# Two-layer attention trunk: chunked relative-bias attention, then forgetting attention

A Trainium2 kernel in Tile, and a series of changes to it. Each change is traced through the code, then its result is given.

Weights stream in blocks of two 128-row slices: `sp` loads a `raw` tile, ScalarE and VectorE split it into `hi` and `lo`, and `mm3` accumulates three PE products per slice in PSUM. While a `unit` runs its 8 or 16 batches, `drive` advances a side generator that performs the attention of a two-head group, the transposition of `xin`, the forget gate or, at first, the splitting of `x_t`. `turn` transposes a tile by 32×32 VectorE blocks into `Y` and sixteen small DMA copies into `Z`. Most attention tiles live in the `att` pool with one slot per tag, so a tag's next tile waits until every access to the previous one is done. Dependencies follow the order in which the generators place reads and writes, and the framework adds the semaphores.

## The reference

~~~python
import jax, jax.numpy as jnp
from jax import lax
import numpy as np
D_MODEL = 2048
BATCH = 1
SEQ = 256
DEPTH = 2
CHUNK = 64
EXPAND = 2
D_INNER = EXPAND * D_MODEL
HEAD_DIM = 128
N_HEADS = D_INNER // HEAD_DIM
N_LEFT_CHUNKS = 8
BAND = (N_LEFT_CHUNKS + 1) * CHUNK
REL_CLIP = 256
N_REL = 2 * REL_CLIP + 1
Q_BLOCK = 128
N_A_LAYERS = DEPTH // 2
N_B_LAYERS = DEPTH - N_A_LAYERS
EPS = 1e-6
NEG_INF = -1e30
kernel_name = "yoco_chunked_relbias_forgetting_attn"
def rms_norm(x, g):
    xf = x.astype(jnp.float32)
    y = xf * lax.rsqrt(jnp.mean(xf * xf, axis=-1, keepdims=True) + EPS)
    return (y * g.astype(jnp.float32)).astype(x.dtype)
def split_heads(t):
    return t.reshape(t.shape[0], t.shape[1], N_HEADS, HEAD_DIM)
def chunked_relbias_attention(q, k, v, rel_bias):
    b, s = q.shape[0], q.shape[1]
    n_chunks = s // CHUNK
    pad = N_LEFT_CHUNKS * CHUNK
    k_pad = jnp.pad(k, ((0, 0), (pad, 0), (0, 0), (0, 0)))
    v_pad = jnp.pad(v, ((0, 0), (pad, 0), (0, 0), (0, 0)))
    qi = jnp.arange(CHUNK)[:, None]
    kj = jnp.arange(BAND)[None, :]
    rel_idx = jnp.clip(pad + qi - kj, -REL_CLIP, REL_CLIP) + REL_CLIP
    bias = rel_bias.astype(jnp.float32)[:, rel_idx]
    scale = HEAD_DIM ** -0.5
    band_pos = jnp.arange(BAND)
    def one_chunk(c):
        start = c * CHUNK
        q_c = lax.dynamic_slice_in_dim(q, start, CHUNK, axis=1)
        k_c = lax.dynamic_slice_in_dim(k_pad, start, BAND, axis=1)
        v_c = lax.dynamic_slice_in_dim(v_pad, start, BAND, axis=1)
        sc = jnp.einsum('bqhd,bkhd->bhqk', q_c, k_c).astype(jnp.float32) * scale + bias
        valid = (start + band_pos) >= pad
        sc = jnp.where(valid[None, None, None, :], sc, NEG_INF)
        p = jax.nn.softmax(sc, axis=-1).astype(v.dtype)
        return jnp.einsum('bhqk,bkhd->bqhd', p, v_c)
    out = lax.map(one_chunk, jnp.arange(n_chunks))
    return jnp.moveaxis(out, 0, 1).reshape(b, s, N_HEADS, HEAD_DIM)
def forgetting_attention(q, k, v, cum_logf_h):
    s = q.shape[1]
    scale = HEAD_DIM ** -0.5
    outs = []
    for i in range(s // Q_BLOCK):
        q0 = i * Q_BLOCK
        end = q0 + Q_BLOCK
        q_b = q[:, q0:end]
        k_b = k[:, :end]
        v_b = v[:, :end]
        sc = jnp.einsum('bqhd,bkhd->bhqk', q_b, k_b).astype(jnp.float32) * scale
        decay = cum_logf_h[:, :, q0:end, None] - cum_logf_h[:, :, None, :end]
        causal = (q0 + jnp.arange(Q_BLOCK))[:, None] >= jnp.arange(end)[None, :]
        sc = jnp.where(causal[None, None], sc + decay, NEG_INF)
        p = jax.nn.softmax(sc, axis=-1).astype(v.dtype)
        outs.append(jnp.einsum('bhqk,bkhd->bqhd', p, v_b))
    return jnp.concatenate(outs, axis=1)
def setup_inputs(seed: int = 0) -> dict:
    key = jax.random.key(seed)
    ks = jax.random.split(key, 16)
    f32 = jnp.float32
    d_scale = D_MODEL ** -0.5
    out_scale = 0.5 * D_INNER ** -0.5
    x = jax.random.normal(ks[0], (BATCH, SEQ, D_MODEL), f32)
    a_norm = 1.0 + 0.02 * jax.random.normal(ks[1], (N_A_LAYERS, D_MODEL), f32)
    a_w_in = d_scale * jax.random.normal(ks[2], (N_A_LAYERS, D_MODEL, 4 * D_INNER), f32)
    a_rel_bias = 0.1 * jax.random.normal(ks[3], (N_A_LAYERS, N_HEADS, N_REL), f32)
    a_w_out = out_scale * jax.random.normal(ks[4], (N_A_LAYERS, D_INNER, D_MODEL), f32)
    kv_norm = 1.0 + 0.02 * jax.random.normal(ks[5], (D_MODEL,), f32)
    kv_w = d_scale * jax.random.normal(ks[6], (D_MODEL, 2 * D_INNER), f32)
    f_w = d_scale * jax.random.normal(ks[7], (D_MODEL, N_HEADS), f32)
    f_b = jnp.linspace(1.0, 5.0, N_HEADS, dtype=f32) + 0.1 * jax.random.normal(ks[8], (N_HEADS,), f32)
    b_norm = 1.0 + 0.02 * jax.random.normal(ks[9], (N_B_LAYERS, D_MODEL), f32)
    b_w_in = d_scale * jax.random.normal(ks[10], (N_B_LAYERS, D_MODEL, 2 * D_INNER), f32)
    b_w_out = out_scale * jax.random.normal(ks[11], (N_B_LAYERS, D_INNER, D_MODEL), f32)
    final_norm = 1.0 + 0.02 * jax.random.normal(ks[12], (D_MODEL,), f32)
    return {"x": x, "a_norm": a_norm, "a_w_in": a_w_in, "a_rel_bias": a_rel_bias,
            "a_w_out": a_w_out, "kv_norm": kv_norm, "kv_w": kv_w, "f_w": f_w,
            "f_b": f_b, "b_norm": b_norm, "b_w_in": b_w_in, "b_w_out": b_w_out,
            "final_norm": final_norm}
def reference(x, a_norm, a_w_in, a_rel_bias, a_w_out, kv_norm, kv_w, f_w, f_b,
              b_norm, b_w_in, b_w_out, final_norm):
    b, s, _ = x.shape
    k_sh = v_sh = cum_logf_h = None
    for layer in range(DEPTH):
        if layer < N_A_LAYERS:
            h = rms_norm(x, a_norm[layer])
            q, k, v, g = jnp.split(h @ a_w_in[layer], 4, axis=-1)
            o = chunked_relbias_attention(split_heads(q), split_heads(k), split_heads(v),
                                          a_rel_bias[layer]).reshape(b, s, D_INNER)
            x = x + (o * jax.nn.silu(g)) @ a_w_out[layer]
        else:
            if layer == N_A_LAYERS:
                h_kv = rms_norm(x, kv_norm)
                k_s, v_s = jnp.split(h_kv @ kv_w, 2, axis=-1)
                k_sh, v_sh = split_heads(k_s), split_heads(v_s)
                logf = jax.nn.log_sigmoid((h_kv @ f_w + f_b).astype(jnp.float32))
                cum_logf_h = jnp.transpose(jnp.cumsum(logf, axis=1), (0, 2, 1))
            lb = layer - N_A_LAYERS
            h = rms_norm(x, b_norm[lb])
            q, g = jnp.split(h @ b_w_in[lb], 2, axis=-1)
            o = forgetting_attention(split_heads(q), k_sh, v_sh, cum_logf_h).reshape(b, s, D_INNER)
            x = x + (o * jax.nn.silu(g)) @ b_w_out[lb]
    return rms_norm(x, final_norm)
_drawn_inputs = setup_inputs
def setup_inputs(seed=0):
    import zlib
    import numpy as np
    out = dict(_drawn_inputs(seed))
    spreads = {}
    factors = {'a_norm': 8.0,
     'a_rel_bias': 8.0,
     'kv_norm': 8.0,
     'f_w': 2.932,
     'b_norm': 8.0,
     'final_norm': 2.903}
    for name, (base, spread) in spreads.items():
        noise = np.random.default_rng([zlib.crc32(name.encode()), seed]).standard_normal(out[name].shape)
        drawn = base * np.exp(spread * noise) if base else spread * noise
        out[name] = __import__('jax').numpy.asarray(drawn.astype(out[name].dtype))
    for name, factor in factors.items():
        out[name] = (out[name] * factor).astype(out[name].dtype)
    return out
~~~

## The kernel

This version passes the check below.

~~~python
import numpy as np
from contextlib import ExitStack
import concourse.bass as bass
import concourse.tile as tile
from concourse import mybir
from concourse.masks import make_identity
from concourse._compat import with_exitstack
F32 = mybir.dt.float32
F32R = mybir.dt.float32r
AF = mybir.ActivationFunctionType
OP = mybir.AluOpType
AX = mybir.AxisListType
P = 128
S = 256
NT = S // P
D = 2048
DI = 4096
H = 32
DH = 128
CHUNK = 64
REL = 256
NREL = 2 * REL + 1
EPS = 1e-6
NEG = -1e30
SCALE = DH ** -0.5
KD = D // P
KI = DI // P
HG = 2
NG = H // HG
GC = HG * DH
UN = 512
KB = 2
SQ = 32
NQ = P // SQ
RAW = 3
SPLIT = 4
DEPTH = 3
LATE = 8
KEPT = 5
BIG = 8
TERMS = 8
QK_STEPS = {0: 1, 6: 1, 7: 2}
PV_STEPS = {0: 1, 6: 1, 7: 2}
B1_STEPS = {0: 1, 6: 1, 7: 2}
B2_STEPS = {0: 1, 6: 1, 7: 2}
XT_STEPS = {0: 1, 5: 1, 6: 1, 7: 1, 8: 1}
LAST_STEPS = {0: 1, 5: 1, 6: 1, 7: 1, 8: 1, 12: 1, 13: 1, 14: 1}
def r32(ap):
    return ap.bitcast(F32)
@with_exitstack
def trunk(ctx, tc, x, x_t, a_norm, a_w_in, a_rel, a_w_out, kv_norm, kv_w, f_w, f_b,
          b_norm, b_w_in, b_w_out, final_norm, out):
    nc = tc.nc
    pe, act, dve, pool, sp = nc.tensor, nc.scalar, nc.vector, nc.gpsimd, nc.sync
    const = ctx.enter_context(tc.tile_pool(name="const", bufs=1))
    big = ctx.enter_context(tc.tile_pool(name="big", bufs=16))
    stream = ctx.enter_context(tc.tile_pool(name="stream", bufs=3))
    att = ctx.enter_context(tc.tile_pool(name="att", bufs=1))
    small = ctx.enter_context(tc.tile_pool(name="small", bufs=2))
    ps_acc = ctx.enter_context(tc.tile_pool(name="ps_acc", bufs=4, space=bass.MemoryType.PSUM))
    ps_at = ctx.enter_context(tc.tile_pool(name="ps_at", bufs=4, space=bass.MemoryType.PSUM))
    dram = ctx.enter_context(tc.tile_pool(name="dram", bufs=1, space=bass.MemoryType.DRAM))
    def bank(name):
        return ps_at.tile([P, 512], F32, name=name, tag="at")
    def big_tile(shape, dt, name):
        return big.tile(shape, dt, name=name, tag="big")
    xf = x.rearrange("b (t p) d -> p (b t) d", p=P)
    of = out.rearrange("b (t p) d -> p (b t) d", p=P)
    ident = const.tile([P, P], F32, name="ident")
    make_identity(nc, ident)
    gain = const.tile([P, 3 * KD], F32, name="gain")
    warm = const.tile([P, 1], F32, name="warm")
    pool.memset(warm, 0.0)
    act.activation(warm, warm, AF.Exp)
    def load_gains(norms, k0, eng):
        n = len(norms) * KD
        grow = small.tile([2 * KD, P], F32, name=f"grow{k0}", tag="grow", bufs=1)
        for i, g in enumerate(norms):
            eng.dma_start(out=grow[i * KD:(i + 1) * KD, :], in_=g.rearrange("(k p) -> k p", p=P))
        ps = bank(f"gain_ps{k0}")
        pe.transpose(ps[:, :n], grow[:n], ident[:n, :n])
        return dve.tensor_copy(gain[:, k0:k0 + n], ps[:, :n])
    gain_a = load_gains([a_norm], 0, act)
    GA, GKV, GB = 0, KD, 2 * KD
    def rstd_of(ssq, name):
        v = small.tile([P, NT], F32, name=f"v_{name}", tag="rs_v")
        dve.tensor_scalar(v, ssq, 1.0 / D, EPS, op0=OP.mult, op1=OP.add)
        sd = small.tile([P, NT], F32, name=f"sd_{name}", tag="rs_sd")
        act.activation(sd, v, AF.Sqrt)
        y = small.tile([P, NT], F32, name=f"y_{name}", tag="rs_y")
        dve.reciprocal(y, sd)
        r = const.tile([P, NT], F32, name=f"rstd_{name}")
        e = small.tile([P, NT], F32, name=f"e_{name}", tag="rs_e")
        dve.tensor_mul(e, y, y)
        dve.tensor_mul(e, e, v)
        dve.tensor_scalar(e, e, -0.5, 1.5, op0=OP.mult, op1=OP.add)
        dve.tensor_mul(r, y, e)
        hr = const.tile([P, NT], F32, name=f"half_{name}")
        dve.tensor_scalar(hr, r, 0.5, None, op0=OP.mult)
        return r, hr
    class Stat:
        def __init__(self, name, n):
            self.hi = [big_tile([P, BIG, S], F32R, name=f"{name}h{i}") for i in range(n // BIG)]
            self.lo = [big_tile([P, BIG, S], F32R, name=f"{name}l{i}") for i in range(n // BIG)]
        def h(self, k):
            return self.hi[k // BIG][:, k % BIG, :]
        def l(self, k):
            return self.lo[k // BIG][:, k % BIG, :]
    def advance(side, n=1):
        if side is not None:
            for _ in range(n):
                next(side, None)
    def finish(side):
        advance(side, 99)
    made = []
    def split_x(dst, src_ps, k, g0, like=lambda v: v):
        hi, lo = like(dst.h(k)), like(dst.l(k))
        gk = gain[:, g0 + k:g0 + k + 1]
        made.append(act.activation(hi, src_ps, AF.Copy, scale=gk))
        dve.scalar_tensor_tensor(lo, src_ps, gk, r32(hi), op0=OP.mult, op1=OP.subtract)
    def x_to_T(src, k0, outs):
        banks = []
        for c in range(0, 4, 2):
            ps = bank(f"xT_{k0 + c}")
            for i in range(2):
                for t in range(NT):
                    pe.transpose(ps[:, i * S + t * P:i * S + (t + 1) * P],
                                 src[t][:, (c + i) * P:(c + i + 1) * P], ident)
            banks.append(ps)
        for c in range(4):
            for dst, g0 in outs:
                split_x(dst, banks[c // 2][:, c % 2 * S:(c % 2 + 1) * S], k0 + c, g0)
            yield
    done = []
    def mm3(acc, lhs, k, t, hi, lo, nk):
        ts = slice(t * P, (t + 1) * P)
        pe.matmul(acc[t], lhs.h(k)[:, ts], hi, start=k == 0, stop=False)
        pe.matmul(acc[t], lhs.h(k)[:, ts], lo, start=False, stop=False)
        done.append(pe.matmul(acc[t], lhs.l(k)[:, ts], hi, start=False, stop=k == nk - 1))
    class Feed:
        def __init__(self, specs):
            self.todo = ((spec, b) for spec in specs for b in range(spec["nk"] // KB))
            self.ready = []
            self.his, self.splits = [], []
        def load(self, spec, b):
            raw = stream.tile([P, KB, UN], F32, name=f"{spec['name']}_raw{b}", tag="raw", bufs=RAW)
            sp.dma_start(out=raw, in_=spec["w"][b])
            return raw
        def begin(self):
            spec, b = next(self.todo, (None, 0))
            return spec and (spec, b, self.load(spec, b))
        def prepare(self, begun=None):
            begun = begun or self.begin()
            if not begun:
                return
            spec, b, raw = begun
            nm, h = spec["name"], b - (spec["nk"] // KB - spec["late"])
            if 0 <= h < spec["kept"]:
                both = big_tile([P, 2, KB, UN], F32R, f"{nm}_keep{b}")
                hi, lo = both[:, 0], both[:, 1]
            else:
                hi = stream.tile([P, KB, UN], F32R, name=f"{nm}_hi{b}", tag="hi", bufs=SPLIT)
                lo = stream.tile([P, KB, UN], F32R, name=f"{nm}_lo{b}", tag="lo", bufs=SPLIT)
            self.his.append(act.activation(hi, raw, AF.Copy))
            self.splits.append(dve.tensor_sub(lo, raw, r32(hi)))
            self.ready.append((hi, lo))
        def fill(self):
            while len(self.ready) <= DEPTH:
                n = len(self.ready)
                self.prepare()
                if len(self.ready) == n:
                    break
        def get(self):
            self.fill()
            return self.ready.pop(0)
    def spec(name, w, nk, late=0, kept=0):
        return dict(name=name, w=w, nk=nk, late=late, kept=kept)
    specs = []
    for g in range(NG):
        specs.append(spec(f"aqk{g}", a_w_in[2 * g], KD))
        specs.append(spec(f"avg{g}", a_w_in[2 * g + 1], KD))
    for u in range(4):
        specs.append(spec(f"ao{u}", a_w_out[u], KI))
    for g in range(NG):
        specs.append(spec(f"bkv{g}", kv_w[g], KD))
        specs.append(spec(f"bqg{g}", b_w_in[g], KD))
    for u in range(4):
        last = u == 3
        specs.append(spec(f"bo{u}", b_w_out[u], KI, LATE if last else 0, KEPT if last else 0))
    feed = Feed(specs)
    order = iter(specs)
    def unit(lhs):
        sp_ = next(order)
        nk, nb = sp_["nk"], sp_["nk"] // KB
        acc = [ps_acc.tile([P, UN], F32, name=f"{sp_['name']}_acc{t}", tag="acc") for t in range(NT)]
        held = []
        for b in range(nb):
            hi, lo = feed.get()
            hold = b >= nb - sp_["late"]
            if hold:
                held.append((b, hi, lo))
            for j in range(KB):
                for t in range(1 if hold else NT):
                    mm3(acc, lhs, b * KB + j, t, hi[:, j], lo[:, j], nk)
            yield acc
        for b, hi, lo in held:
            for j in range(KB):
                mm3(acc, lhs, b * KB + j, 1, hi[:, j], lo[:, j], nk)
    def turn(src, n, name):
        y = att.tile([P, NQ, n, SQ], F32, name=f"{name}Y", tag="Y")
        dve.transpose(y, src.rearrange("p n (j u) -> p j n u", u=SQ))
        z = att.tile([P, NQ, n, SQ], F32, name=f"{name}Z", tag="Z")
        for i in range(NQ):
            for j in range(NQ):
                pool.dma_start(out=z[j * SQ:(j + 1) * SQ, i], in_=y[i * SQ:(i + 1) * SQ, j])
        return z
    def evac_scaled(acc, c0, c1, rs, dst):
        for t in range(NT):
            act.activation(dst[:, t], acc[t][:, c0:c1], AF.Copy, scale=rs[:, t:t + 1])
    def split(srcs, tag):
        n, nt = len(srcs), srcs[0].shape[1]
        hi = att.tile([P, n, nt * P], F32R, name=f"{tag}h", tag=f"{tag}h")
        lo = att.tile([P, n, nt * P], F32R, name=f"{tag}l", tag=f"{tag}l")
        for k, src in enumerate(srcs):
            h, l = (v[:, k].rearrange("p (t i u) -> p t i u", t=nt, u=SQ) for v in (hi, lo))
            act.activation(h, src, AF.Copy)
            dve.tensor_sub(l, src, r32(h))
        return hi, lo
    def dot3(out_, a, b, stop=True):
        pe.matmul(out_, a[0], b[0], start=True, stop=False)
        pe.matmul(out_, a[0], b[1], start=False, stop=False)
        pe.matmul(out_, a[1], b[0], start=False, stop=stop)
    def attention(g, bias1, bias0, qk, vg, half, ocat):
        z = turn(qk.rearrange("p t (c d) -> p (t c) d", d=DH), NT * 2 * HG, "qk")
        qkT = z.rearrange("p i (t c) u -> p c t i u", t=NT)
        yield
        kh, kl = split([qkT[:, HG + i] for i in range(HG)], "wide")
        qh, ql = split([qkT[:, i, 1:] for i in range(HG)], "q1")
        q0 = att.tile([P, HG, P], F32, name="q0", tag="oT")
        act.activation(q0.rearrange("p h (i u) -> p h i u", u=SQ),
                       qkT[:, :HG, 0], AF.Copy)
        yield
        s1p = bank("s1p")[:, :].rearrange("p (i s) -> p i s", i=HG)
        s0p = bank("s0p")[:, :HG * P].rearrange("p (i s) -> p i s", i=HG)
        for i in range(HG):
            dot3(s1p[:, i], (qh[:, i], ql[:, i]), (kh[:, i], kl[:, i]))
        for i in range(HG):
            pe.matmul(s0p[:, i], q0[:, i], qkT[:, HG + i, 0], start=True, stop=True)
        NB = 1 + NT
        sg = att.tile([P, HG * NB + NT * HG, P], F32, name="sg", tag="R")
        sv = sg[:, :HG * NB].rearrange("p (i c) k -> p i (c k)", i=HG)
        nm = small.tile([P, NT, HG], F32, name="nm")
        sm = small.tile([P, NT, HG], F32, name="sm")
        for t, sp_, s_, bias in ((1, s1p, sv[:, :, P:], bias1), (0, s0p, sv[:, :, :P], bias0)):
            dve.scalar_tensor_tensor(s_, sp_, SCALE, bias, op0=OP.mult, op1=OP.add)
            dve.tensor_reduce(nm[:, t], s_, axis=AX.X, op=OP.max, negate=True)
            for i in range(HG):
                act.activation(s_[:, i], s_[:, i], AF.Exp, bias=nm[:, t, i:i + 1],
                               accum_out=sm[:, t, i:i + 1])
            if t:
                yield
        yield
        c = small.tile([P, NT, HG], F32, name="csc")
        dve.reciprocal(c, sm)
        dve.tensor_mul(c, c, half[:, :, None].to_broadcast([P, NT, HG]))
        (vh, vl, v1), gs = vg()
        for t in range(NT):
            for i in range(HG):
                act.activation(sg[:, HG * NB + t * HG + i], gs[:, t, i * DH:(i + 1) * DH], AF.Copy,
                               scale=c[:, t, i:i + 1])
        z = turn(sg, HG * NB + NT * HG, "sg")
        pT = z[:, :, :HG * NB].rearrange("p i (h c) u -> p h c i u", h=HG)
        gT = z[:, :, HG * NB:].rearrange("p i (t h) u -> p h t i u", t=NT)
        yield
        ph, pl = split([pT[:, i, :NT] for i in range(HG)], "wide")
        yield
        op = bank("op").rearrange("p (i s) -> p i s", i=HG)
        for i in range(HG):
            cols = slice(i * DH, (i + 1) * DH)
            dot3(op[:, i], (vh[:, cols], vl[:, cols]), (ph[:, i], pl[:, i]), False)
            pe.matmul(op[:, i, P:], v1[:, cols], pT[:, i, NT], start=False, stop=True)
        yield
        oT = att.tile([P, HG, S], F32, name="oT", tag="oT")
        for i in range(HG):
            dve.tensor_mul(*(v[:, i].rearrange("p (t i u) -> p t i u", t=NT, u=SQ) for v in (oT, op)), gT[:, i])
        h0 = g * HG
        hi = ocat.hi[h0 // BIG][:, h0 % BIG:h0 % BIG + HG, :]
        lo = ocat.lo[h0 // BIG][:, h0 % BIG:h0 % BIG + HG, :]
        act.activation(hi, oT, AF.Copy)
        dve.tensor_sub(lo, oT, r32(hi))
        yield
    def v_split(acc, c0, rs):
        hi = att.tile([P, GC], F32R, name="vh")
        lo = att.tile([P, GC], F32R, name="vl")
        v1 = att.tile([P, GC], F32, name="v1")
        src = acc[0][:, c0:c0 + GC]
        act.activation(hi, src, AF.Copy, scale=rs[:, 0:1])
        dve.scalar_tensor_tensor(lo, src, rs[:, 0:1], r32(hi), op0=OP.mult, op1=OP.subtract)
        act.activation(v1, acc[1][:, c0:c0 + GC], AF.Copy, scale=rs[:, 1:2])
        return hi, lo, v1
    def rows(n, name):
        return att.tile([P, NT, n], F32, name=name, tag="R")
    def gate_from(acc, c0, half):
        gs = att.tile([P, NT, GC], F32, name="gs")
        for t in range(NT):
            th = gs[:, t]
            act.activation(th, acc[t][:, c0:c0 + GC], AF.Tanh, scale=half[:, t:t + 1])
            dve.scalar_tensor_tensor(gs[:, t], th, 1.0, acc[t][:, c0:c0 + GC], op0=OP.add, op1=OP.mult)
        return gs
    xT = Stat("xT", KD)
    xr = [big_tile([P, BIG, S], F32, name=f"xr{i}") for i in range(KD // BIG)]
    xs = [big_tile([P, D], F32, name=f"x{t}") for t in range(NT)]
    ssq = const.tile([P, NT, 4], F32, name="ssq")
    def load_xT(k0, k1):
        sp.dma_start(out=xr[k0 // BIG][:, k0 % BIG:k0 % BIG + k1 - k0], in_=x_t[:, k0:k1])
    def split_xT(k0, k1):
        for k in range(k0, k1):
            split_x(xT, xr[k // BIG][:, k % BIG], k, GA)
    def norm_a():
        junk = att.tile([P, UN], F32, name="junk", tag="tb")
        for q in range(4):
            cs = slice(q * UN, (q + 1) * UN)
            for t in range(NT):
                dve.scalar_tensor_tensor(junk, xs[t][:, cs], 1.0, xs[t][:, cs],
                                         op0=OP.mult, op1=OP.mult, accum_out=ssq[:, t, q:q + 1])
        tot = const.tile([P, NT], F32, name="tot")
        dve.tensor_reduce(tot, ssq, axis=AX.X, op=OP.add)
        return rstd_of(tot, "a")
    def first():
        for k in range(4, KD, 2):
            split_xT(k, k + 2)
            yield
        for t in range(NT):
            sp.dma_start(out=xs[t], in_=xf[:, t])
        yield
    with tc.issue_after(gain_a.ins):
        load_xT(0, 2)
        raw0 = feed.begin()
        load_xT(2, 4)
        split_xT(0, 1)
        with tc.issue_after(made[-1].ins):
            feed.prepare(raw0)
        split_xT(1, 2)
        raw1 = feed.begin()
        load_xT(4, 8)
        split_xT(2, 4)
        feed.prepare(raw1)
        feed.prepare()
        load_xT(8, 12)
        feed.prepare()
        load_xT(12, 16)
    ahead = first()
    oA = Stat("oA", KI)
    def side_a(g, accs):
        tb = att.tile([P, HG, S], F32, name="tb", tag="tb")
        for lo_, hi_, c0 in ((0, CHUNK, CHUNK), (CHUNK, P, 0)):
            sp.dma_start(out=tb[lo_:hi_, :, c0:], in_=bass.AP(
                tensor=a_rel.tensor, offset=a_rel.offset + g * HG * NREL + REL + 1 - P + lo_ + c0,
                ap=[[1, hi_ - lo_], [NREL, HG], [1, S - c0]]))
        pool.memset(tb[:CHUNK, :, :CHUNK], NEG)
        bias1 = tb[:, :, ::-1]
        bias0 = tb[:, :, P - 1::-1]
        qk = rows(UN, "qk")
        evac_scaled(accs["qk"], 0, UN, rsA, qk)
        yield
        def vg():
            return accs["v"], accs["g"]
        yield from attention(g, bias1, bias0, qk, vg, halfA, oA)
    def close_vg(accs):
        accs["v"] = v_split(accs["vg"], 0, rsA)
        accs["g"] = gate_from(accs["vg"], GC, halfA)
    def drive(gen, side, steps, at=None, do=None):
        acc = None
        for i, acc in enumerate(gen):
            advance(side, steps.get(i, 0))
            if i == at:
                do()
        return acc
    prev = None
    for g in range(NG):
        accs = {}
        accs["qk"] = drive(unit(xT),
                           prev if g else ahead, PV_STEPS if g else {i: 1 for i in range(7)})
        if g == 0:
            load_gains([kv_norm, b_norm], KD, sp)
            with tc.issue_after(feed.splits[6].ins):
                rsA, halfA = norm_a()
        finish(prev)
        prev = side_a(g, accs)
        advance(prev)
        accs["vg"] = drive(unit(xT), prev, QK_STEPS)
        close_vg(accs)
    x1d = dram.tile([P, NT, D], F32, name="x1d")
    ssq1 = const.tile([P, NT, 4], F32, name="ssq1")
    xkv = Stat("xkv", KD)
    xb = Stat("xb", KD)
    def x1_to_T(xin, u):
        z = turn(xin.rearrange("p t (c d) -> p (t c) d", d=P), NT * 4, "xin")
        xinT = z.rearrange("p i (t c) u -> p c t i u", t=NT)
        yield
        for i in range(4):
            for dst, g0 in ((xkv, GKV), (xb, GB)):
                for t in range(NT):
                    split_x(dst, xinT[:, i, t], u * 4 + i, g0,
                            lambda v: v[:, t * P:(t + 1) * P].rearrange("p (i u) -> p i u", u=SQ))
            yield
    def xin_loader(src, cs):
        held = []
        def load():
            held.append(att.tile([P, NT, UN], F32, name="xin", tag="R"))
            sp.dma_start(out=held[0], in_=src[:, :, cs])
        return load, held
    for u in range(4):
        cs = slice(u * UN, (u + 1) * UN)
        load, xin = xin_loader(xf, cs)
        acc = drive(unit(oA), prev, XT_STEPS if u else PV_STEPS, 8, load)
        finish(prev)
        xin = xin[0]
        prev = None
        for t in range(NT):
            dve.tensor_add(xin[:, t], acc[t], xin[:, t])
            sp.dma_start(out=x1d[:, t, cs], in_=xin[:, t])
        if u < 3:
            prev = x1_to_T(xin, u)
        else:
            finish(x_to_T([xin[:, t] for t in range(NT)], u * 4, [(xkv, GKV), (xb, GB)]))
        for t in range(NT):
            act.activation(att.tile([P, UN], F32, name="junk", tag="tb"), xin[:, t], AF.Square, accum_out=ssq1[:, t, u:u + 1])
    tot1 = const.tile([P, NT], F32, name="tot1")
    dve.tensor_reduce(tot1, ssq1, axis=AX.X, op=OP.add)
    rsB, halfB = rstd_of(tot1, "b")
    fw = att.tile([P, KD, H], F32, name="fw", tag="tb")
    sp.dma_start(out=fw, in_=f_w.rearrange("(k p) h -> p k h", p=P))
    fwh = att.tile([P, KD, H], F32R, name="fwh", tag="wideh")
    fwl = att.tile([P, KD, H], F32R, name="fwl", tag="widel")
    act.activation(fwh, fw, AF.Copy)
    dve.tensor_sub(fwl, fw, r32(fwh))
    fb = const.tile([P, H], F32, name="fb")
    sp.dma_start(out=fb, in_=bass.AP(tensor=f_b.tensor, offset=f_b.offset, ap=[[0, P], [1, H]]))
    cum = const.tile([P, NT, H], F32, name="cum")
    cumd = dram.tile([H, S], F32, name="cumd")
    def forget():
        zp = bank("zp")[:H, :S]
        for k in range(KD):
            pe.matmul(zp, fwh[:, k], xkv.h(k), start=k == 0, stop=False)
            pe.matmul(zp, fwl[:, k], xkv.h(k), start=False, stop=False)
            pe.matmul(zp, fwh[:, k], xkv.l(k), start=False, stop=k == KD - 1)
        zT = const.tile([H, S], F32, name="cTs")
        act.activation(zT, zp, AF.Copy)
        yield
        ps = bank("fps")
        for t in range(NT):
            pe.transpose(ps[:, t * H:(t + 1) * H], zT[:, t * P:(t + 1) * P], ident[:H, :H])
        n = NT * H
        wt = att.tile([P, 6, n], F32, name="f_work", tag="tb")
        w = {nm: wt[:, i] for i, nm in enumerate(("z", "a", "e", "s", "s2", "q"))}
        w["l"] = const.tile([P, n], F32, name="f_l")
        for t in range(NT):
            dve.scalar_tensor_tensor(w["z"][:, t * H:(t + 1) * H], ps[:, t * H:(t + 1) * H],
                                     rsB[:, t:t + 1], fb, op0=OP.mult, op1=OP.add)
        dve.scalar_tensor_tensor(w["a"], w["z"], -1.0, w["z"], op0=OP.mult, op1=OP.max)
        act.activation(w["e"], w["a"], AF.Exp, scale=-1.0)
        dve.tensor_scalar(w["s2"], w["e"], 2.0, None, op0=OP.add)
        dve.reciprocal(w["s"], w["s2"])
        dve.tensor_mul(w["s"], w["s"], w["e"])
        dve.tensor_mul(w["s2"], w["s"], w["s"])
        dve.tensor_scalar(w["q"], w["s2"], 1.0 / (2 * TERMS + 1), None, op0=OP.mult)
        for i in range(TERMS - 1, 0, -1):
            dve.scalar_tensor_tensor(w["q"], w["q"], 1.0 / (2 * i + 1), w["s2"], op0=OP.add, op1=OP.mult)
        dve.scalar_tensor_tensor(w["q"], w["q"], 1.0, w["s"], op0=OP.add, op1=OP.mult)
        dve.tensor_scalar(w["a"], w["z"], 0.0, None, op0=OP.min)
        dve.scalar_tensor_tensor(w["l"], w["q"], -2.0, w["a"], op0=OP.mult, op1=OP.add)
        yield
        triu = att.tile([P, P], F32, name="triu", tag="vh")
        pool.memset(triu, 1.0)
        pool.affine_select(out=triu, in_=triu, compare_op=OP.is_ge, fill=0.0, base=0,
                           pattern=[[1, P]], channel_multiplier=-1)
        ones = att.tile([P, P], F32, name="ones", tag="vl")
        pool.memset(ones, 1.0)
        cp = bank("cp")
        for t in range(NT):
            for c in range(t + 1):
                pe.matmul(cp[:, t * H:(t + 1) * H], triu if c == t else ones, w["l"][:, c * H:(c + 1) * H],
                          start=c == 0, stop=c == t)
        dve.tensor_copy(cum, cp[:, :n].rearrange("p (t h) -> p t h", t=NT))
        yield
        cT = bank("cT")
        for t in range(NT):
            pe.transpose(cT[:H, t * P:(t + 1) * P], cum[:, t], ident)
        dve.tensor_copy(zT, cT[:H, :S])
        sp.dma_start(out=cumd, in_=zT)
        yield
    oB = Stat("oB", KI)
    def side_b(g, accs):
        cb = att.tile([P, HG, S], F32, name="cb", tag="tb")
        sp.dma_start(out=cb, in_=bass.AP(tensor=cumd.tensor, offset=cumd.offset + g * HG * S,
                                           ap=[[0, P], [S, HG], [1, S]]))
        d0 = att.tile([P, HG, P], F32, name="d0")
        for i in range(HG):
            h = g * HG + i
            act.activation(d0[:, i], cb[:, i, :P], AF.Identity, bias=cum[:, 0, h:h + 1], scale=-1.0)
            act.activation(cb[:, i], cb[:, i], AF.Identity, bias=cum[:, 1, h:h + 1], scale=-1.0)
        for ap in (cb[:, :, P:], d0):
            pool.affine_select(out=ap, in_=ap, compare_op=OP.is_ge, fill=NEG, base=0,
                               pattern=[[0, HG], [-1, P]], channel_multiplier=1)
        qk = rows(UN, "qk")
        evac_scaled(accs["kv"], 0, GC, rsB, qk[:, :, GC:])
        v = v_split(accs["kv"], GC, rsB)
        evac_scaled(accs["qg"], 0, GC, rsB, qk[:, :, :GC])
        gs = gate_from(accs["qg"], GC, halfB)
        yield
        yield from attention(g, cb, d0, qk, lambda: (v, gs), halfB, oB)
    prev = None
    fg = forget()
    for g in range(NG):
        accs = {}
        accs["kv"] = drive(unit(xkv), prev, B1_STEPS)
        accs["qg"] = drive(unit(xb),
                           prev if g else fg, B2_STEPS if g else {1: 1, 2: 1, 4: 1, 6: 1})
        finish(prev)
        prev = side_b(g, accs)
        advance(prev, 1)
    gfin = big_tile([P, D], F32, name="gfin")
    sp.dma_start(out=gfin, in_=bass.AP(tensor=final_norm.tensor, offset=final_norm.offset, ap=[[0, P], [1, D]]))
    ssq2 = const.tile([P, NT, 4], F32, name="ssq2")
    xg = [big_tile([P, D], F32, name=f"xg{t}") for t in range(NT)]
    def residual(acc, xin, u, t):
        cs = slice(u * UN, (u + 1) * UN)
        dve.tensor_add(xin[:, t], acc[t], xin[:, t])
        act.activation(att.tile([P, UN], F32, name="junk", tag="tb"), xin[:, t], AF.Square,
                       accum_out=ssq2[:, t, u:u + 1])
        dve.scalar_tensor_tensor(xg[t][:, cs], xin[:, t], -0.5, gfin[:, cs], op0=OP.mult, op1=OP.mult)
    part = const.tile([P, NT], F32, name="part")
    def norm_head():
        dve.tensor_reduce(part, ssq2[:, :, :3], axis=AX.X, op=OP.add)
        dve.tensor_scalar(part, part, 1.0 / D, EPS, op0=OP.mult, op1=OP.add)
    def finish_tile(t):
        w = small.tile([P, 5], F32, name=f"fin{t}", tag="fin")
        v, sd, y, e, r = (w[:, i:i + 1] for i in range(5))
        dve.tensor_scalar(v, ssq2[:, t, 3:4], 1.0 / D, part[:, t:t + 1], op0=OP.mult, op1=OP.add)
        act.activation(sd, v, AF.Sqrt)
        dve.reciprocal(y, sd)
        dve.scalar_tensor_tensor(e, y, v, y, op0=OP.mult, op1=OP.mult)
        dve.scalar_tensor_tensor(r, e, -3.0, y, op0=OP.add, op1=OP.mult)
        for u in range(4):
            cs = slice(u * UN, (u + 1) * UN)
            if u % 2:
                act.activation(xg[t][:, cs], xg[t][:, cs], AF.Copy, scale=r)
            else:
                dve.tensor_scalar(xg[t][:, cs], xg[t][:, cs], r, None, op0=OP.mult)
            sp.dma_start(out=of[:, t, cs], in_=xg[t][:, cs])
    for u in range(4):
        load, xin = xin_loader(x1d, slice(u * UN, (u + 1) * UN))
        last = u == 3
        acc = drive(unit(oB), prev, LAST_STEPS, 9, load)
        finish(prev)
        xin = xin[0]
        prev = None
        for t in range(NT):
            residual(acc, xin, u, t)
            if u == 2 and t == 1:
                norm_head()
            if last:
                finish_tile(t)
_INS = ["x", "x_t", "a_norm", "a_w_in", "a_rel_bias", "a_w_out", "kv_norm", "kv_w", "f_w", "f_b",
        "b_norm", "b_w_in", "b_w_out", "final_norm"]
def _units(w, starts):
    k = w.shape[0] // P
    out = []
    for parts in starts:
        n = UN // len(parts)
        cols = np.concatenate([w[:, c:c + n] for c in parts], axis=1)
        out.append(cols.reshape(k // KB, KB, P, UN).transpose(0, 2, 1, 3))
    return np.ascontiguousarray(np.stack(out))
def kernel(**inputs):
    import concourse.bacc as bacc
    from concourse.bass_utils import run_bass_kernel_spmd
    given = {n: np.asarray(a) for n, a in inputs.items()}
    for name in ("a_norm", "a_w_in", "a_rel_bias", "a_w_out", "b_norm", "b_w_in", "b_w_out"):
        given[name] = given[name].reshape(given[name].shape[1:])
    given["x_t"] = given["x"].reshape(S, KD, P).transpose(2, 1, 0)
    pairs = [[i * DI + g * GC, (i + 1) * DI + g * GC] for g in range(NG) for i in (0, 2)]
    given["a_w_in"] = _units(given["a_w_in"], pairs)
    for name in ("kv_w", "b_w_in"):
        given[name] = _units(given[name], pairs[::2])
    for name in ("a_w_out", "b_w_out"):
        given[name] = _units(given[name], [[u * UN] for u in range(4)])
    nc = bacc.Bacc("TRN2", target_bir_lowering=False, num_devices=1)
    arrays, args = {}, []
    for name in _INS:
        a = np.ascontiguousarray(given[name])
        arrays[f"in_{name}"] = a
        args.append(nc.dram_tensor(f"in_{name}", a.shape, mybir.dt.from_np(a.dtype), kind="ExternalInput").ap())
    o = nc.dram_tensor("out_0", (1, S, D), F32, kind="ExternalOutput").ap()
    with tile.TileContext(nc) as tc:
        trunk(tc, *args, o)
    r = run_bass_kernel_spmd(nc, [arrays], core_ids=[0])
    return r.results[0]["out_0"]
~~~

## The check

Each version is built for the chip and then run in the instruction-level simulator with its race detector on. The run must end, and the outputs must be finite and agree with the reference within bounds. A version can fail by a data race (a PSUM bank conflict among them), a semaphore race, a deadlock, NaN or inf, wrong values, a read of memory that it has not written, or a refusal by the build. The simulator fills memory that was never written with NaN and refuses most reads of bytes that still belong to an earlier tile. Tile gives a tile its slot at its first write; tiles of one tag take their slots in the order in which the code first writes them, while other ready work may be reordered; a deadlock over slots is found when the kernel is built.

## Change 1, to the kernel above

~~~diff
--- before.py
+++ after.py
@@ -39,12 +39,12 @@
 KEPT = 5
 BIG = 8
 TERMS = 8
-QK_STEPS = {0: 1, 6: 1, 7: 2}
-PV_STEPS = {0: 1, 6: 1, 7: 2}
-B1_STEPS = {0: 1, 6: 1, 7: 2}
-B2_STEPS = {0: 1, 6: 1, 7: 2}
-XT_STEPS = {0: 1, 5: 1, 6: 1, 7: 1, 8: 1}
-LAST_STEPS = {0: 1, 5: 1, 6: 1, 7: 1, 8: 1, 12: 1, 13: 1, 14: 1}
+QK_STEPS = {0: 1, 4: 1, 5: 1, 6: 1}
+PV_STEPS = {0: 1, 4: 1, 5: 1, 6: 1}
+B1_STEPS = {0: 1, 4: 1, 5: 1, 6: 1}
+B2_STEPS = {0: 1, 4: 1, 5: 1, 6: 1}
+XT_STEPS = {0: 1, 4: 1, 5: 1, 6: 1, 7: 1}
+LAST_STEPS = {0: 1, 4: 1, 5: 1, 6: 1, 7: 1, 11: 1, 12: 1, 13: 1}
 def r32(ap):
     return ap.bitcast(F32)
 @with_exitstack
@@ -212,7 +212,7 @@
         z = att.tile([P, NQ, n, SQ], F32, name=f"{name}Z", tag="Z")
         for i in range(NQ):
             for j in range(NQ):
-                pool.dma_start(out=z[j * SQ:(j + 1) * SQ, i], in_=y[i * SQ:(i + 1) * SQ, j])
+                sp.dma_start(out=z[j * SQ:(j + 1) * SQ, i], in_=y[i * SQ:(i + 1) * SQ, j])
         return z
     def evac_scaled(acc, c0, c1, rs, dst):
         for t in range(NT):
~~~

The change moves the side-generator advances to earlier batches in all six step tables and issues the `z` copies of `turn` from `sp` instead of `pool`. Two things are to be checked: whether the `z` copies can always issue among the `raw` loads on the SP queue without a circular wait, and whether the advances in `QK_STEPS` still stop before `attention` calls `vg()`.

`turn` fills `y` with one `dve.transpose` and issues 16 copies into the one `Z` slot. They wait for that transpose and for the readers of the previous `z`. A `raw` load waits for the `act.activation` and `dve.tensor_sub` that emptied one of 3 `raw` slots; those wait for matmuls that free one of 4 `hi`/`lo` pairs. `fill` prepares a block only after the popped block's matmuls stand in the code, except those that `bo3` holds back, on slots that no later block takes. The Trainium skill ("DMA: Bandwidth & Descriptors") places semaphore waits on the issuing sequencer. Every awaited instruction stands earlier in the code than its waiter, so code order satisfies SP and no circle forms.

`advance(prev)` stops at the first yield of `side_a`. `attention` has four yields before `vg()`: after `turn`, after `q0`, at `t` = 1, and after the loop. `QK_STEPS` gives four advances, at batches 0, 4, 5 and 6 of 8, so `close_vg` comes before the fifth. `LAST_STEPS` gives all eight, writing `oB` after batch 13; batch 15 reads heads 30 and 31.

Verdict: it passes the check.

Result: the version passed the check.

## Change 2, to the kernel above

~~~diff
--- before.py
+++ after.py
@@ -452,7 +452,7 @@
         for t in range(NT):
             pe.transpose(ps[:, t * H:(t + 1) * H], zT[:, t * P:(t + 1) * P], ident[:H, :H])
         n = NT * H
-        wt = att.tile([P, 6, n], F32, name="f_work", tag="tb")
+        wt = att.tile([P, 6, n], F32, name="f_work", tag="junk")
         w = {nm: wt[:, i] for i, nm in enumerate(("z", "a", "e", "s", "s2", "q"))}
         w["l"] = const.tile([P, n], F32, name="f_l")
         for t in range(NT):
~~~

The change gives `f_work` in `forget` the tag `junk`, which no other tile uses, instead of the shared tag `tb`. Two things are to be checked: whether the `att` pool with a separate `junk` slot still fits in SBUF beside the other pools, and whether `cb`, which now follows `fw` in the `tb` slot, is still loaded only after `forget` has written `cumd`.

`big` takes 16 × 8 = 128 KiB per partition, and `stream` takes 12 + 16 + 16 = 44. With tiles padded to 32 bytes a partition, `const` takes 2720 bytes, 2.66 KiB. In `att` the tags are `Y` 5, `Z` 5, `wide` 4, `q1` 2, `oT` 2, `R` 5, `vh`, `vl` and `v1` 3, `gs` 2, `tb` 2 and `d0` 1: 31 KiB. `f_work` holds 6 × 64 floats, so `junk` adds 1.5 and `att` becomes 32.5. The Trainium skill ("SBUF — State Buffer") leaves 224 − 16 = 208 KiB. The first four pools take 207.16. `small`, opened last, needs `grow` at 512 bytes and eight tags of 2 × 32 bytes: 1 KiB. Less than 0.85 remains.

`cumd` is written in the fourth segment of `forget`, and the steps `{1: 1, 2: 1, 4: 1, 6: 1}` give four advances before `side_b` is first advanced. The load of `cb` therefore follows that write, and `fw` was read by `fwh` and `fwl` earlier. That order holds, but the pools need 208.16 KiB and the build cannot place `small`.

Verdict: the build refuses it.

Result: the version was refused by the build.

~~~text
ValueError: Not enough space for pool "small" with 1 kb per partition, max_allocated=0 in MemoryType.SB. There was 0.6875 kb per partition left
  Pool allocated at kernel.py:59
  line 596, in kernel: trunk(tc, *args, o)
~~~

## Change 3, to the kernel above

~~~diff
--- before.py
+++ after.py
@@ -317,7 +317,7 @@
         for k in range(k0, k1):
             split_x(xT, xr[k // BIG][:, k % BIG], k, GA)
     def norm_a():
-        junk = att.tile([P, UN], F32, name="junk", tag="tb")
+        junk = att.tile([P, UN], F32, name="junk", tag="junk")
         for q in range(4):
             cs = slice(q * UN, (q + 1) * UN)
             for t in range(NT):
~~~

The change gives the scratch tile `junk` of `norm_a` a tag of its own, while the other scratch tiles of that name stay on `tb`. Two things are to be checked: whether the first `tb` of `side_a` is wholly written before `bias1` and `bias0` read it, and whether SBUF has room for the added `junk` slot next to `tb`.

`tb` is [128, 2, 256]. The first DMA fills partitions 0–63 from column 64 on, the second fills partitions 64–127 from column 0, and `pool.memset(tb[:CHUNK, :, :CHUNK], NEG)` fills the remaining 64 × 64 corner of each head. All three stand before the first yield of `side_a`. `bias1` and `bias0` are views first read by `dve.scalar_tensor_tensor` in `attention`, three and four advances later, so `tb` is wholly written when read.

`junk` in `norm_a` is [128, 512] floats, 2 KiB per partition, and its tag is new. `tb` stays 2 KiB, because `tb`, `fw` and `cb` still use it. The other `att` tags are `Y` 5, `Z` 5, `wide` 4, `q1` 2, `oT` 2, `R` 5, the three `v` tiles 3, `gs` 2 and `d0` 1, so `att` grows from 31 to 33 KiB. `const` at 2.66, `big` at 128, `stream` at 44 and `att` at 33 make 207.66. Of the 208 KiB usable, 0.34 is left for `small`, which needs 512 bytes for `grow` and 8 × 2 × 32 for its other tags: 1 KiB. The pool does not fit, so the build stops.

Verdict: the build refuses it.

Result: the version was refused by the build.

~~~text
ValueError: Not enough space for pool "small" with 1 kb per partition, max_allocated=0 in MemoryType.SB. There was 0.1875 kb per partition left
  Pool allocated at kernel.py:59
  line 596, in kernel: trunk(tc, *args, o)
~~~

## Change 4, to the kernel above

~~~diff
--- before.py
+++ after.py
@@ -39,10 +39,10 @@
 KEPT = 5
 BIG = 8
 TERMS = 8
-QK_STEPS = {0: 1, 6: 1, 7: 2}
-PV_STEPS = {0: 1, 6: 1, 7: 2}
-B1_STEPS = {0: 1, 6: 1, 7: 2}
-B2_STEPS = {0: 1, 6: 1, 7: 2}
+QK_STEPS = {0: 1, 5: 1, 6: 1, 7: 1}
+PV_STEPS = {0: 1, 5: 1, 6: 1, 7: 1}
+B1_STEPS = {0: 1, 5: 1, 6: 1, 7: 1}
+B2_STEPS = {0: 1, 5: 1, 6: 1, 7: 1}
 XT_STEPS = {0: 1, 5: 1, 6: 1, 7: 1, 8: 1}
 LAST_STEPS = {0: 1, 5: 1, 6: 1, 7: 1, 8: 1, 12: 1, 13: 1, 14: 1}
 def r32(ap):
~~~

The change spreads the last three advances in `QK_STEPS`, `PV_STEPS`, `B1_STEPS` and `B2_STEPS` over batches 5, 6 and 7. Two things are to be checked: whether `QK_STEPS` leaves `attention` short of `vg()` until `close_vg` has run, and whether each single-buffered tile under `R`, `Z` and the `wide` tags has its last read before the next tile of its tag is needed.

`advance(prev)` takes `side_a` to its first yield, after `evac_scaled`. `attention` then yields after `turn`, after `q0`, inside the loop at `t` = 1, and after the loop; `vg()` stands behind the fourth. `QK_STEPS` now advances at batches 0, 5, 6 and 7 of 8, four times in all. The generator rests at that fourth yield while `close_vg` fills `accs["v"]` and `accs["g"]`; the next advance is in the following unit.

Number the resumes of `attention` 1 to 8. Under `R`, `qk` is read by `turn` in 1, `sg` is written from 3 and last read by `turn` in 5. Under `Z`, the first `z` is read by `split` and `q0` in 2 and by the `s0p` matmul in 3; the second is written in 5 and read in 6, 7 and 8. Under `wide`, `kh` and `kl` are written in 2 and read in 3; `ph` and `pl` are written in 6 and read in 7. `finish(prev)` precedes the next group. `xin` is loaded at batch 8, after resume 5 at batch 0, and in the `oB` loop at batch 9, after resume 5 at batch 8. Every last read precedes the tag's next write.

Verdict: it passes the check.

Result: the version passed the check.

## Change 5, on top of change 1

~~~diff
--- before.py
+++ after.py
@@ -43,8 +43,7 @@
 PV_STEPS = {0: 1, 4: 1, 5: 1, 6: 1}
 B1_STEPS = {0: 1, 4: 1, 5: 1, 6: 1}
 B2_STEPS = {0: 1, 4: 1, 5: 1, 6: 1}
-XT_STEPS = {0: 1, 4: 1, 5: 1, 6: 1, 7: 1}
-LAST_STEPS = {0: 1, 4: 1, 5: 1, 6: 1, 7: 1, 11: 1, 12: 1, 13: 1}
+BO_STEPS = {0: 1, 4: 1, 5: 1, 6: 1, 7: 1}
 def r32(ap):
     return ap.bitcast(F32)
 @with_exitstack
@@ -236,7 +235,7 @@
         yield
         kh, kl = split([qkT[:, HG + i] for i in range(HG)], "wide")
         qh, ql = split([qkT[:, i, 1:] for i in range(HG)], "q1")
-        q0 = att.tile([P, HG, P], F32, name="q0", tag="oT")
+        q0 = att.tile([P, HG, P], F32, name="q0")
         act.activation(q0.rearrange("p h (i u) -> p h i u", u=SQ),
                        qkT[:, :HG, 0], AF.Copy)
         yield
@@ -280,7 +279,7 @@
             dot3(op[:, i], (vh[:, cols], vl[:, cols]), (ph[:, i], pl[:, i]), False)
             pe.matmul(op[:, i, P:], v1[:, cols], pT[:, i, NT], start=False, stop=True)
         yield
-        oT = att.tile([P, HG, S], F32, name="oT", tag="oT")
+        oT = att.tile([P, HG, S], F32, name="oT")
         for i in range(HG):
             dve.tensor_mul(*(v[:, i].rearrange("p (t i u) -> p t i u", t=NT, u=SQ) for v in (oT, op)), gT[:, i])
         h0 = g * HG
@@ -317,7 +316,7 @@
         for k in range(k0, k1):
             split_x(xT, xr[k // BIG][:, k % BIG], k, GA)
     def norm_a():
-        junk = att.tile([P, UN], F32, name="junk", tag="tb")
+        junk = att.tile([P, UN], F32, name="junk", tag="junk")
         for q in range(4):
             cs = slice(q * UN, (q + 1) * UN)
             for t in range(NT):
@@ -369,12 +368,10 @@
     def close_vg(accs):
         accs["v"] = v_split(accs["vg"], 0, rsA)
         accs["g"] = gate_from(accs["vg"], GC, halfA)
-    def drive(gen, side, steps, at=None, do=None):
+    def drive(gen, side, steps):
         acc = None
         for i, acc in enumerate(gen):
             advance(side, steps.get(i, 0))
-            if i == at:
-                do()
         return acc
     prev = None
     for g in range(NG):
@@ -404,18 +401,15 @@
                     split_x(dst, xinT[:, i, t], u * 4 + i, g0,
                             lambda v: v[:, t * P:(t + 1) * P].rearrange("p (i u) -> p i u", u=SQ))
             yield
-    def xin_loader(src, cs):
-        held = []
-        def load():
-            held.append(att.tile([P, NT, UN], F32, name="xin", tag="R"))
-            sp.dma_start(out=held[0], in_=src[:, :, cs])
-        return load, held
+    def xin_tile():
+        return att.tile([P, NT, UN], F32, name="xin", tag="xin")
     for u in range(4):
         cs = slice(u * UN, (u + 1) * UN)
-        load, xin = xin_loader(xf, cs)
-        acc = drive(unit(oA), prev, XT_STEPS if u else PV_STEPS, 8, load)
+        xin = xin_tile()
+        for t in range(NT):
+            sp.dma_start(out=xin[:, t], in_=xf[:, t, cs])
+        acc = drive(unit(oA), prev, BO_STEPS if u else PV_STEPS)
         finish(prev)
-        xin = xin[0]
         prev = None
         for t in range(NT):
             dve.tensor_add(xin[:, t], acc[t], xin[:, t])
@@ -425,11 +419,11 @@
         else:
             finish(x_to_T([xin[:, t] for t in range(NT)], u * 4, [(xkv, GKV), (xb, GB)]))
         for t in range(NT):
-            act.activation(att.tile([P, UN], F32, name="junk", tag="tb"), xin[:, t], AF.Square, accum_out=ssq1[:, t, u:u + 1])
+            act.activation(att.tile([P, UN], F32, name="junk", tag="junk"), xin[:, t], AF.Square, accum_out=ssq1[:, t, u:u + 1])
     tot1 = const.tile([P, NT], F32, name="tot1")
     dve.tensor_reduce(tot1, ssq1, axis=AX.X, op=OP.add)
     rsB, halfB = rstd_of(tot1, "b")
-    fw = att.tile([P, KD, H], F32, name="fw", tag="tb")
+    fw = att.tile([P, KD, H], F32, name="fw", tag="junk")
     sp.dma_start(out=fw, in_=f_w.rearrange("(k p) h -> p k h", p=P))
     fwh = att.tile([P, KD, H], F32R, name="fwh", tag="wideh")
     fwl = att.tile([P, KD, H], F32R, name="fwl", tag="widel")
@@ -452,7 +446,7 @@
         for t in range(NT):
             pe.transpose(ps[:, t * H:(t + 1) * H], zT[:, t * P:(t + 1) * P], ident[:H, :H])
         n = NT * H
-        wt = att.tile([P, 6, n], F32, name="f_work", tag="tb")
+        wt = att.tile([P, 6, n], F32, name="f_work", tag="junk")
         w = {nm: wt[:, i] for i, nm in enumerate(("z", "a", "e", "s", "s2", "q"))}
         w["l"] = const.tile([P, n], F32, name="f_l")
         for t in range(NT):
@@ -527,7 +521,7 @@
     def residual(acc, xin, u, t):
         cs = slice(u * UN, (u + 1) * UN)
         dve.tensor_add(xin[:, t], acc[t], xin[:, t])
-        act.activation(att.tile([P, UN], F32, name="junk", tag="tb"), xin[:, t], AF.Square,
+        act.activation(att.tile([P, UN], F32, name="junk", tag="junk"), xin[:, t], AF.Square,
                        accum_out=ssq2[:, t, u:u + 1])
         dve.scalar_tensor_tensor(xg[t][:, cs], xin[:, t], -0.5, gfin[:, cs], op0=OP.mult, op1=OP.mult)
     part = const.tile([P, NT], F32, name="part")
@@ -550,11 +544,11 @@
                 dve.tensor_scalar(xg[t][:, cs], xg[t][:, cs], r, None, op0=OP.mult)
             sp.dma_start(out=of[:, t, cs], in_=xg[t][:, cs])
     for u in range(4):
-        load, xin = xin_loader(x1d, slice(u * UN, (u + 1) * UN))
+        xin = xin_tile()
+        sp.dma_start(out=xin, in_=x1d[:, :, u * UN:(u + 1) * UN])
         last = u == 3
-        acc = drive(unit(oB), prev, LAST_STEPS, 9, load)
+        acc = drive(unit(oB), prev, BO_STEPS)
         finish(prev)
-        xin = xin[0]
         prev = None
         for t in range(NT):
             residual(acc, xin, u, t)
~~~

The change gives `q0`, `oT`, `xin` and the scratch tiles separate tags, loads `xin` before each output unit, and replaces `XT_STEPS` and `LAST_STEPS` with `BO_STEPS`. Two things are to be checked: whether the `att` pool with the added `q0`, `xin` and `junk` slots fits in SBUF, and whether `BO_STEPS` lets the last `side_b` write `oB` before `unit(oB)` reads its final heads.

`att` has one slot per tag. `R` keeps 5 KiB for `sg` (10 × 128 floats), `Y` and `Z` take 5 each, `wide` 4, `q1` 2, `oT` 2, the three `v` tiles 3, `gs` 2, `tb` 2 and `d0` 1. The new tags add `q0` 1, `xin` 4 (2 × 512 floats) and `junk` 2, so `att` needs 38 KiB. Before it come `const` at 2.66, `big` at 16 × 8 = 128 and `stream` at 12 + 16 + 16 = 44, together 174.66. Of 208 KiB usable, 33.34 is left, and `att` cannot be placed.

`BO_STEPS` gives five advances, at batches 0, 4, 5, 6 and 7. The last `side_b` stands at its first yield, with eight yields of `attention` ahead; the eighth follows the writes of `oB`. Three segments are left for `finish(prev)`, after all 16 batches. Batch 15 reads `k` = 30 and 31, so those heads are read before any write. That second fault is one for a run to meet; the missing SBUF stops the build before one begins.

Verdict: the build refuses it.

Result: the version was refused by the build.

~~~text
ValueError: Not enough space for pool "att" with 38 kb per partition, max_allocated=0 in MemoryType.SB. There was 33.1875 kb per partition left
  Pool allocated at kernel.py:57
  line 590, in kernel: trunk(tc, *args, o)
~~~

## Change 6, to the kernel above

~~~diff
--- before.py
+++ after.py
@@ -212,7 +212,7 @@
         z = att.tile([P, NQ, n, SQ], F32, name=f"{name}Z", tag="Z")
         for i in range(NQ):
             for j in range(NQ):
-                pool.dma_start(out=z[j * SQ:(j + 1) * SQ, i], in_=y[i * SQ:(i + 1) * SQ, j])
+                sp.dma_start(out=z[j * SQ:(j + 1) * SQ, i], in_=y[i * SQ:(i + 1) * SQ, j])
         return z
     def evac_scaled(acc, c0, c1, rs, dst):
         for t in range(NT):
@@ -236,7 +236,7 @@
         yield
         kh, kl = split([qkT[:, HG + i] for i in range(HG)], "wide")
         qh, ql = split([qkT[:, i, 1:] for i in range(HG)], "q1")
-        q0 = att.tile([P, HG, P], F32, name="q0", tag="oT")
+        q0 = att.tile([P, HG, P], F32, name="q0")
         act.activation(q0.rearrange("p h (i u) -> p h i u", u=SQ),
                        qkT[:, :HG, 0], AF.Copy)
         yield
@@ -280,7 +280,7 @@
             dot3(op[:, i], (vh[:, cols], vl[:, cols]), (ph[:, i], pl[:, i]), False)
             pe.matmul(op[:, i, P:], v1[:, cols], pT[:, i, NT], start=False, stop=True)
         yield
-        oT = att.tile([P, HG, S], F32, name="oT", tag="oT")
+        oT = att.tile([P, HG, S], F32, name="oT")
         for i in range(HG):
             dve.tensor_mul(*(v[:, i].rearrange("p (t i u) -> p t i u", t=NT, u=SQ) for v in (oT, op)), gT[:, i])
         h0 = g * HG
~~~

The change issues the `z` copies of `turn` from `sp` instead of `pool` and gives `q0` and `oT` separate slots. Two things are to be checked: whether the additional `q0` slot fits in the SBUF left by the other tiles and pools, and whether the `z` copies and the `raw` loads can share the SP queue without either waiting on the other in a cycle.

`q0` is [128, 2, 128] floats, 1 KiB, and had lain inside the 2 KiB slot of `oT`. The tags of `att` become `Y` 5, `Z` 5, `wide` 4, `q1` 2, `q0` 1, `oT` 2, `R` 5, the `v` tiles 3, `gs` 2, `tb` 2 and `d0` 1: 32 KiB. `const` is 2720 bytes with each tile padded to 32 bytes, 2.66 KiB; `big` is 128, `stream` 44 and `small` 1. The sum is 207.66. The Trainium skill ("SBUF — State Buffer") leaves 224 − 16 = 208 KiB, so the slot fits.

The 16 copies of a `turn` wait for the `dve.transpose` into `y` and for the readers of the previous `z`. A `raw` load waits for the `act.activation` and `dve.tensor_sub` of the block that held one of 3 slots; these wait for PE to release one of 4 `hi`/`lo` pairs. `fill` keeps four blocks ready and prepares another only after the popped block's matmuls are in the code, except those that `bo3` holds back, on slots that no later block takes. Each wait points to an earlier line, so SP in code order can always issue its next DMA and no circle forms.

Verdict: it passes the check.

Result: the version passed the check.
